# A change to a kernel

A Trainium2 kernel in Tile. Each change is traced through the code before it is run; then its result is given, and at the end why.

## The inputs

From the reference program:

~~~python
D_MODEL = 1024
BATCH = 1
SEQ = 1024
DEPTH = 1
DEC_BATCH = 1
DEC_SEQ = 32
PAST_LEN = 512
CHUNK = 64
H_A = 4
DK_A = 128
DV_A = 256
GATE_RANK = 16
GATE_TAU = 16.0
H_B = 8
HD_B = 64
BAND_CHUNKS = 8
REL_CLIP = 128
D_FF = 2816
CONV_W = 3
PLE_DIM = 256
EPS = 1e-6
QK_A = H_A * DK_A
V_A = H_A * DV_A
W_B = H_B * HD_B
REACH = BAND_CHUNKS * CHUNK
IN_SIZES = (QK_A, QK_A, V_A, V_A, GATE_RANK, W_B, W_B, W_B, D_MODEL, D_MODEL)
N_IN = sum(IN_SIZES)
kernel_name = 'hybrid_gla_chunkband_stream_step'
_drawn_inputs = setup_inputs
def setup_inputs(seed: int = 0) -> dict:
    key = jax.random.key(seed)
    ks = iter(jax.random.split(key, 32))
    nrm = lambda shape, scale: scale * jax.random.normal(next(ks), shape, jnp.float32)
    gain = lambda shape: 1.0 + nrm(shape, 0.01)
    lc = min(REACH, PAST_LEN)
    return {
        'x_prompt': nrm((BATCH, SEQ, D_MODEL), 1.0),
        'x_sample': nrm((DEC_BATCH, DEC_SEQ, D_MODEL), 1.0),
        'cache_attn_k': nrm((DEPTH, DEC_BATCH, lc, H_B, HD_B), 1.0),
        'cache_attn_v': nrm((DEPTH, DEC_BATCH, lc, H_B, HD_B), 1.0),
        'state_gla': nrm((DEPTH, DEC_BATCH, H_A, DK_A, DV_A), 1.0),
        'state_conv': nrm((DEPTH, DEC_BATCH, CONV_W - 1, D_FF), 1.0),
        'p_prompt': nrm((DEPTH, BATCH, SEQ, PLE_DIM), 1.0),
        'p_sample': nrm((DEPTH, DEC_BATCH, DEC_SEQ, PLE_DIM), 1.0),
        'g_pre_mix': gain((DEPTH, D_MODEL)),
        'w_in': nrm((DEPTH, D_MODEL, N_IN), D_MODEL ** -0.5),
        'w_a2': nrm((DEPTH, GATE_RANK, QK_A), GATE_RANK ** -0.5),
        'b_a2': nrm((DEPTH, QK_A), 0.1),
        'g_gla': gain((DEPTH, V_A)),
        'rel_bias': nrm((DEPTH, H_B, 2 * REL_CLIP + 1), 0.1),
        'w_br_a': nrm((DEPTH, V_A, D_MODEL), V_A ** -0.5),
        'w_br_b': nrm((DEPTH, W_B, D_MODEL), W_B ** -0.5),
        'w_out': nrm((DEPTH, D_MODEL, D_MODEL), D_MODEL ** -0.5),
        'g_post_mix': gain((DEPTH, D_MODEL)),
        'g_pre_ffn': gain((DEPTH, D_MODEL)),
        'w_up': nrm((DEPTH, D_MODEL, 2 * D_FF), D_MODEL ** -0.5),
        'conv_w': nrm((DEPTH, CONV_W, D_FF), CONV_W ** -0.5),
        'conv_b': nrm((DEPTH, D_FF), 0.02),
        'w_down': nrm((DEPTH, D_FF, D_MODEL), D_FF ** -0.5),
        'g_post_ffn': gain((DEPTH, D_MODEL)),
        'g_pre_ple': gain((DEPTH, D_MODEL)),
        'w_ple_gate': nrm((DEPTH, D_MODEL, D_MODEL), D_MODEL ** -0.5),
        'w_ple': nrm((DEPTH, PLE_DIM, D_MODEL), PLE_DIM ** -0.5),
        'g_post_ple': gain((DEPTH, D_MODEL)),
    }
def setup_inputs(seed=0):
    import zlib
    import numpy as np
    out = dict(_drawn_inputs(seed))
    spreads = {}
    factors = {'g_pre_mix': 3.649,
     'g_gla': 36.903,
     'rel_bias': 19.592,
     'g_post_mix': 35.787,
     'g_pre_ffn': 32.343,
     'conv_b': 21.021,
     'g_post_ffn': 196.482,
     'g_pre_ple': 193.336,
     'g_post_ple': 200.0,
     'cache_attn_k': 8.0,
     'cache_attn_v': 8.0,
     'state_conv': 4.205}
    for name, (base, spread) in spreads.items():
        noise = np.random.default_rng([zlib.crc32(name.encode()), seed]).standard_normal(out[name].shape)
        drawn = base * np.exp(spread * noise) if base else spread * noise
        out[name] = __import__('jax').numpy.asarray(drawn.astype(out[name].dtype))
    for name, factor in factors.items():
        out[name] = (out[name] * factor).astype(out[name].dtype)
    return out
~~~

## The kernel

This version passes the check below. Parts that the changes do not touch are left out, as marked.

~~~python
import contextlib
import numpy as np
import concourse.bass as bass
import concourse.bacc as bacc
import concourse.tile as tile
from concourse import mybir
from concourse.bass_utils import run_bass_kernel_spmd
from concourse.masks import make_identity
F32 = mybir.dt.float32
F32R = mybir.dt.float32r
U8 = mybir.dt.uint8
AF = mybir.ActivationFunctionType
ALU = mybir.AluOpType
P = 128
D = 1024
KT = 8
NP = 1024
NS = 32
T = NP + NS
# ... lines 20 to 23 left out
FT = 22
# ... lines 25 to 36 left out
EVB = 5
# ... lines 38 to 84 left out
UP_PLAIN = 4
WS_ENG = (0, 0, 0, 0)
# ... lines 87 to 93 left out
def emit(tc, a):
    nc = tc.nc
    ve, ac, po, pe, dma = nc.vector, nc.scalar, nc.gpsimd, nc.tensor, nc.sync
    uid = [0]
    E3 = (ve, ac, po)
# ... lines 99 to 101 left out
    def pool(name, bufs=1, side="left"):
        return tc.alloc_tile_pool(name=name, bufs=bufs, side=side, reuse_waits="tile")
    def tl(p, shape, dt=F32, tag=None, bufs=None):
        tag = tag or nm("t")
        kw = {} if bufs is None else {"bufs": bufs}
        return p.tile(list(shape), dt, name=nm(tag), tag=tag, **kw)
    psum = tc.alloc_tile_pool(name="psum", bufs=1, space=bass.MemoryType.PSUM, reuse_waits="tile")
    banks = list(PS_BAND)
    dram = tc.alloc_tile_pool(name="dram", bufs=1, space=bass.MemoryType.DRAM)
# ... lines 111 to 114 left out
    def repsum(spec):
        nonlocal psum
        psum.release()
        psum = tc.alloc_tile_pool(name=nm("psum"), bufs=1, space=bass.MemoryType.PSUM, reuse_waits="tile")
        banks[:] = spec
    def ps_mm():
        return tl(psum, [P, 512], tag="mm", bufs=banks[0])
    def ps_two():
        return tl(psum, [P, 2, 512], tag="two", bufs=banks[2])
    def ps_one():
        return tl(psum, [P, 512], tag="one", bufs=banks[1])
    cst = pool("cst")
    wp = pool("wp")
    ev = pool("ev")
    def evt():
        return tl(ev, [P, T], tag="ev", bufs=EVB)
    vec = tl(cst, [P, N_VEC], tag="vec")
    onesM = tl(cst, [P, P], tag="onesM")
    po.memset(onesM, 1.0 / D)
    onesH = tl(cst, [P, P], tag="onesH")
    po.memset(onesH, 1.0 / 256)
    ones = {}
    for key, t in (("D", onesM), ("H", onesH)):
        ones[key] = tl(cst, [P, P], F32R, tag="ones" + key + "r")
        ac.activation(ones[key], t, AF.Copy)
# ... lines 140 to 146 left out
    def rstd(s, rows=P):
        c, a = next((c, a) for c, (a, b) in enumerate(CHUNKS) if a <= s.start and s.stop <= b)
# ... lines 149 to 153 left out
    def raw_weight(dt=F32):
        return tl(wp, [P, 2, T // 2], dt, tag="raw", bufs=2).rearrange("p j t -> p (j t)")[:, : KT * P].rearrange("p (k c) -> p k c", c=P)
    def weights(src, eng=po, parts=1):
        raw = raw_weight()
        n = KT // parts
        for i in range(0, KT, n):
            dma.dma_start(raw[:, i : i + n], src[:, i : i + n])
        n = min(n, KT // 2)
        hi, lo = [], []
        with tc.high_priority():
            for i in range(0, KT, n):
                if i % (KT // 2) == 0:
                    hi.append(tl(wp, [P, KT // 2, P], F32R, tag="whi", bufs=4))
                    lo.append(tl(wp, [P, KT // 2, P], F32R, tag="wlo", bufs=4))
                b, d = slice(i, i + n), slice(i % 4, i % 4 + n)
                ac.activation(hi[-1][:, d], raw[:, b], AF.Copy)
                eng.tensor_tensor(lo[-1][:, d], raw[:, b], hi[-1][:, d], op=ALU.subtract)
        return hi, lo
    def passes(src, count, eng):
        kept = {}
        order = list(range(count))
        while True:
            for i, n in enumerate(order):
# ... lines 177 to 179 left out
                for m in order[: max(0, i - 1)]:
                    kept.pop(m, None)
            order = order[-2:] + order[-3::-1]
    def product(ps, hi, lo, blocks, xh, xl, first=True, last=True):
        n = len(blocks)
        for i, (b, kt) in enumerate(blocks):
            h, l = hi[b // 4][:, b % 4], lo[b // 4][:, b % 4]
# ... lines 187 to 189 left out
    def split_hi_lo(hi, lo, src):
        ac.activation(hi, src, AF.Copy)
        ve.tensor_tensor(lo, src, hi, op=ALU.subtract)
    def log_exp():
        tc.keep_in_program_order(ac.preload_act_table_set("natural_log_exp_and_others"))
    def inv_rms(out, acc, sel, tmp, nb=2, more=(), split=False):
        n = acc.shape[-1]
        ps = ps_one()[:, :n]
# ... lines 198 to 205 left out
        else:
            for i, t in enumerate((acc, *more)):
# ... lines 208 to 211 left out
        ac.activation(y0, y0, AF.Exp, scale=-0.5)
        ve.tensor_tensor(t, y0, y0, op=ALU.mult)
        ve.scalar_tensor_tensor(t, t, -0.5, ps, op0=ALU.mult, op1=ALU.mult)
        ve.scalar_tensor_tensor(out, t, 1.5, y0, op0=ALU.add, op1=ALU.mult)
    def sum_squares(acc, i, src, eps_term, tmp, add=ve):
# ... lines 217 to 226 left out
    d_pl = tl(dram, [8, P, T], tag="d_pl")
# ... lines 228 to 251 left out
    for n in range(KT):
        hi, lo = wple[n // 4]
        z = evt()
        for c in range(NC):
            s = chunk(c)
            ps = ps_mm()[:, : s.stop - s.start]
            product(ps, hi, lo, [(2 * (n % 4) + k, k) for k in range(2)], lambda k: ph[:, k, s], lambda k: pl[:, k, s])
# ... lines 259 to 266 left out
    for kt in range(KT):
# ... lines 268 to 271 left out
        if kt % 2:
            po.tensor_tensor(q, x, x, op=ALU.mult)
# ... lines 274 to 277 left out
        elif kt > 1:
            ve.tensor_tensor(accx, accx, x, op=ALU.add)
    import contextlib
    def hpri(f):
        return tc.high_priority() if f else contextlib.nullcontext()
    log_exp()
    for c in range(NC):
        s = chunk(c)
        inv_rms(rstd(s), accx[:, s], "D", st, split=NS_START)
    st.release()
    pp.release()
    HT, HC, HK = T // 2, T // 4, KT // 2
    FH = FT // 2
    wd = a["w_down"]
    d_s = tl(dram, [4, KT // 2, P, FH, P], tag="d_s")
    PIECES = ((0, 4), (4, 8), (8, FH))
    def down_sums():
        def step(d, src, j):
            if src[0] == "sum":
                x = d_s[src[1], j]
# ... lines 298 to 306 stand in the diff
            for d, src in group:
                for j in range(KT // 2):
                    step(d, src, j)
                    yield
            have.update(d for d, src in group)
    sums_left = down_sums()
    def project(n, evac):
        next(sums_left, None)
        hi, lo = weights(a["w_in"][n])
        for c in range(NC):
            s = chunk(c)
            ps = ps_mm()[:, : s.stop - s.start]
            product(ps, hi, lo, [(k, k) for k in range(KT)], lambda k: xh[:, k, s], lambda k: xl[:, k, s])
            with tc.high_priority():
                evac(ps, s)
    def to_tile(t):
        return lambda ps, s: ve.tensor_tensor(t[:, s], ps, rstd(s), op=ALU.mult)
    ap = pool("ap")
    d_alr = tl(dram, [80, T], F32R, tag="d_alr")
    alr = evt()[:16]
# ... lines 327 to 334 left out
        ps = ps_mm()[:48, : s.stop - s.start]
# ... lines 336 to 341 left out
    ast = tl(ev, [P, T], F32R, tag="ev", bufs=EVB)[:80]
    po.memset(ast.bitcast(F32), 0.0)
# ... lines 344 to 346 left out
    po.dma_start(d_alr, ast)
    ap.release()
    d_ob = tl(dram, [4, P, T], tag="d_ob")
    bp = pool("bp")
    def band_project(hp):
        split = [[tl(bp, [P, w], F32R, tag=f"{x}{hd}") for x, w in (("qs", T), ("kh", T + 512), ("kl", T + 512))] for hd in range(2)]
        kf, qf, vf = evt(), evt(), evt()
# ... lines 354 to 374 left out
        ps = ps_one()
# ... lines 376 to 381 left out
    def band_head(hp, hd, qf, kf, kc, split, vs, ob, sums):
# ... lines 383 to 387 left out
        for part, src in ((slice(0, T), kf), (slice(T, T + 512), kc)):
            ac.activation(kh[r, part], src[r], AF.Copy)
            E3[KLL].tensor_tensor(kl[r, part], src[r], kh[r, part], op=ALU.subtract)
# ... lines 391 to 397 left out
        po.memset(bias[64:128, NS : NS + 64], NEG)
        po.memset(bias[0:64, NS + 576 : NS + 640], NEG)
        def probs(q0, nq, k0, w, b0):
# ... lines 401 to 415 left out
            with hp_if(HPF & 4):
                ac.activation(s, s, AF.Exp, scale=-1.0, bias=sm[:nq], accum_out=sums[:nq, q0 // P : q0 // P + 1])
            return s
        def transposed(parts, nq, out):
            tp = ps_one()
            for i, (s, k0, n) in enumerate(parts):
# ... lines 422 to 431 left out
        def pair(t):
# ... lines 433 to 449 left out
            def third():
# ... lines 451 to 454 left out
                for i, (k, j0, j1) in enumerate(work):
# ... lines 456 to 479 left out
    d_ga = tl(dram, [8, P, T], tag="d_ga")
    d_gb = tl(dram, [8, P, T], tag="d_gb")
    todo_gates = [(n, w, d) for n in range(8) for w, d in ((GA0, d_ga), (GB0, d_gb))]
    def gates(cnt):
        for n, w0, dst in todo_gates[:cnt]:
            g = evt()
            project(w0 + n, to_tile(g))
            ac.activation(g, g, AF.Sigmoid)
            dma.dma_start(dst[n], g)
        del todo_gates[:cnt]
    d_inv = tl(dram, [4, 2, 9 * P], tag="d_inv")
    for hp in range(4):
        qf, kf, kc, split, vs = band_project(hp)
        ob = evt()
        if PSL and hp == 3:
            repsum(PSL)
        sums = [tl(bp, [P, 9], tag="sums", bufs=2) for hd in range(2)]
        work = []
        for hd in range(2):
            po.memset(sums[hd], 1.0)
            work += band_head(hp, hd, qf, kf, kc, split[hd], vs, ob, sums[hd])
# ... lines 501 to 507 left out
        ps = ps_one()
        for hd in range(2):
            ve.reciprocal(sums[hd], sums[hd])
            pe.transpose(ps[:9, hd * P : hd * P + P], sums[hd], ident)
# ... lines 512 to 514 left out
        if NORM == 1:
            rb = evt()
# ... lines 517 to 524 left out
    d_oa = tl(dram, [8, P, T], tag="d_oa")
    d_sr = tl(dram, [8, P, T], tag="d_sr")
# ... lines 527 to 529 left out
    def constants():
# ... lines 531 to 533 left out
        for l in range(7):
            m = 1 << l
            mf = tl(gp, [P, 64], tag="mf", bufs=2)
            po.memset(mf, 1.0)
            v = mf.rearrange("p (n m) -> p n m", m=m)
            pat = [[-2 * m, 64 // m], [0, m]]
            po.affine_select(out=v, in_=v, pattern=pat, compare_op=ALU.is_ge, fill=0.0, base=0, channel_multiplier=1)
            pat = [[2 * m, 64 // m], [0, m]]
            po.affine_select(out=v, in_=v, pattern=pat, compare_op=ALU.is_ge, fill=0.0, base=m - 1, channel_multiplier=-1)
# ... lines 543 to 545 left out
        for i in range(2):
            scores.append(tl(gp, [P, P], tag=f"scores{i}"))
            po.memset(scores[i], 0.0)
        scores_s = tl(gp, [NS, NS], tag="scores_s")
        po.memset(scores_s, 0.0)
# ... lines 551 to 553 left out
    def gla_project(h):
# ... lines 555 to 558 left out
        for part in (ORD0 if h == 0 else ORD):
            if part == "q":
                project(Q0 + h, lambda ps, s: ve.scalar_tensor_tensor(q[:, s], ps, float(P ** -0.5), rstd(s), op0=ALU.mult, op1=ALU.mult))
            elif part == "k":
                project(K0 + h, to_tile(k))
            elif part == "r":
                gla_rest(h)
            elif part == "v":
                vf.append(evt())
# ... lines 568 to 579 left out
    def gla_rest(h):
        for j in range(2):
            r = evt()
# ... lines 583 to 585 left out
    def gla_head(h, q, k, vt):
        nonlocal wa2
        b = tl(gp, [P, T], tag="b", bufs=B_BUFS)
        ua, ub, alr = evt(), evt(), tl(ev, [P, T], F32R, tag="ev", bufs=EVB)[:80]
        if wa2 is None:
            wa2 = tl(gp, [80, 512], F32R, tag="wa2")
            raw = tl(gp, [80, 512], tag="wa2f")
            po.memset(raw, 0.0)
            for i in range(0, 80, 32):
                dma.dma_start(raw[i : i + 16], a["w_a2"])
            ac.activation(wa2, raw, AF.Copy)
            ve.tensor_tensor(wa2[64:80], raw[64:80], wa2[64:80], op=ALU.subtract)
        po.dma_start(alr, d_alr)
# ... lines 599 to 604 left out
        ac.activation(ua, ua, AF.Exp, scale=-1.0)
        ac.activation(ua, ua, AF.Ln, bias=1.0)
# ... lines 607 to 614 left out
        ac.activation(qo, qo, AF.Exp, scale=1.0 / TAU)
# ... lines 616 to 711 left out
    for kt in range(4):
        t = evt()
        dma.dma_start(t, d_ob[kt])
        if NORM == 2:
            rb = evt()
# ... lines 717 to 720 left out
    d_tb = tl(dram, [8, P, T], tag="d_tb")
    for n2 in range(4):
        hi, lo = weights(a["w_br_b"][n2])
        for i in range(2):
            n = 2 * n2 + i
            g = evt()
            dma.dma_start(g, d_gb[n])
            for c in range(NC):
                s = chunk(c)
                ps = ps_mm()[:, : s.stop - s.start]
                product(ps, hi, lo, [(4 * i + k, k) for k in range(4)], lambda k: bh[:, k, s], lambda k: bl[:, k, s])
                ve.tensor_tensor(g[:, s], ps, g[:, s], op=ALU.mult)
            dma.dma_start(d_tb[n], g)
    bo.release()
    gp.release()
    psum.release()
    psum = tc.alloc_tile_pool(name="psum_wide", bufs=1, space=bass.MemoryType.PSUM, reuse_waits="tile")
    banks[:] = [MODE, 8 - MODE, 0]
    op = pool("op")
    oa = [[tl(op, [P, T], F32R, tag=f"oa{kt}{x}") for x in "hl"] for kt in range(KT)]
    for kt in range(KT):
        t = evt()
        for c in ((None,) if kt < 6 else range(NC)):
# ... lines 744 to 749 stand in the diff
    for n in range(KT):
        hi, lo = weights(a["w_br_a"][n])
        g, t = evt(), evt()
        dma.dma_start(g, d_ga[n])
        dma.dma_start(t, d_tb[n])
        for c in range(NC):
            s = chunk(c)
            ps = ps_mm()[:, : s.stop - s.start]
            product(ps, hi, lo, [(k, k) for k in range(KT)], lambda k: oa[k][0][:, s], lambda k: oa[k][1][:, s])
# ... lines 759 to 764 stand in the diff
    d_hn = tl(dram, [8, P, T], tag="d_hn")
    hh, hl = mh, ml
    zp = pool("zp", side="right")
    wo = pool("wo", side="right")
    def split_into(p, src, n, eng=ve):
        raw = raw_weight()
        dma.dma_start(raw, src)
        hi, lo = [], []
        for b in (slice(0, KT // 2), slice(KT // 2, KT)):
            hi.append(tl(p, [P, KT // 2, P], F32R, tag="ahi", bufs=n))
            lo.append(tl(p, [P, KT // 2, P], F32R, tag="alo", bufs=n))
            ac.activation(hi[-1], raw[:, b], AF.Copy)
            eng.tensor_tensor(lo[-1], raw[:, b], hi[-1], op=ALU.subtract)
        return hi, lo
    def pairs(t):
        return [t[:, k : k + 2] for k in range(0, KT, 2)]
    def newton(out, ps, tmp):
        y, t = [tl(tmp, [P, CW], tag=n, bufs=1) for n in ("y0", "y1")]
        ac.activation(y, ps, AF.Ln)
        ac.activation(y, y, AF.Exp, scale=-0.5)
        ve.tensor_tensor(t, y, y, op=ALU.mult)
        ve.scalar_tensor_tensor(t, t, -0.5, ps, op0=ALU.mult, op1=ALU.mult)
        ve.scalar_tensor_tensor(out, t, 1.5, y, op0=ALU.add, op1=ALU.mult)
# ... lines 788 to 804 left out
    def norm_steps(tmp, c, z, acc, g, resid, keep, g_next, dst, spill=None):
# ... lines 806 to 837 left out
        for i in range(KT // 2):
# ... lines 839 to 844 left out
            po.dma_start(both(keep, i), zs[i])
# ... lines 846 to 856 left out
        for i in range(KT // 2):
            times(i, g_next, rstd(s))
            if spill is not None:
                po.dma_start(both(spill, i), zs[i])
# ... lines 861 to 882 left out
    for c in range(NC):
# ... lines 884 to 886 left out
        for n in range(KT):
            hi, lo = wout[n]
            ps = ps_mm()
            product(ps[:, :CW], hi, lo, [(k, k) for k in range(KT)], lambda k: mh[:, k, s], lambda k: ml[:, k, s])
# ... lines 891 to 902 left out
    one, two = slice(0, HT), slice(HT, T)
    d_b = tl(dram, [8 * FH, P, HT], tag="d_b")
# ... lines 905 to 907 left out
    def up_buffers(f):
        gx = tl(fp, [P, GW], tag="gx", bufs=3)
        av = tl(fp, [P, T], tag="av", bufs=3)
        po.memset(gx[:, 0:2], 0.0)
        po.tensor_copy(gx[:, NP + 2 : NP + 4], convst[:, f])
        return gx, av
    def activate(f, gx, av):
# ... lines 915 to 920 left out
        po.tensor_copy(convo[:, f, 0:2], gx[:, NP : NP + 2])
        po.tensor_copy(convo[:, f, 2:4], gx[:, GW - 2 : GW])
# ... lines 923 to 926 left out
        for d, x in ((B11, one), (B12, two)) if f % 2 == 0 else ((B21, one), (B22, two)):
            po.dma_start(d[i], av[:, x])
    def row_sums(i, tile):
        x, y = tile(), tile()
        for t, k, d in ((x, 0, B12), (x, 1, B11), (y, 0, B22), (y, 1, B21)):
            po.dma_start(t[:, k], d[i])
        yield
        for o, p, q, op, d in ((x[:, 1], x[:, 1], x[:, 0], ALU.subtract, T1), (x[:, 0], x[:, 0], y[:, 0], ALU.subtract, T3),
                               (y[:, 0], y[:, 0], x[:, 1], ALU.add, T2), (y[:, 1], y[:, 1], y[:, 0], ALU.subtract, T4)):
            ve.tensor_tensor(o, p, q, op=op)
            po.dma_start(d[i], o)
            yield
    def hn_tile():
        return tl(sp, [P, 2, HT], tag="hn", bufs=2)
    def plain_out(gx, av, j, s, ps):
        if j:
            ac.activation(av[:, s], ps, AF.Copy)
        elif s.stop <= NP:
# ... lines 945 to 949 left out
    def up_one(f):
        gx, av = up_buffers(f)
        for j in range(2):
            hi, lo = weights(a["w_up"][f + FT * (1 - j)], ve)
            for c in range(NC):
                s = chunk(c)
                ps = ps_mm()[:, : s.stop - s.start]
                product(ps, hi, lo, [(k, k) for k in range(KT)], lambda k: hh[:, k, s], lambda k: hl[:, k, s])
                plain_out(gx, av, j, s, ps)
        return gx, av
    def up_plain():
        bufs = {}
        steps = [(f, j, c) for cs in ((0, 1), (2,)) for f in range(3) for j in range(2) for c in cs]
        for i, (f, j, c) in enumerate(steps):
# ... lines 964 to 968 left out
            hi, lo = wup[f, j]
            product(ps, hi, lo, [(k, k) for k in range(KT)], lambda k: hh[:, k, s], lambda k: hl[:, k, s])
            if i < 9:
                norm_part(UP_STEPS[i])
            elif i >= 11:
# ... lines 974 to 982 left out
    def quarter_rows(k):
# ... lines 984 to 986 left out
        return b[0][:, one], b[0][:, two], b[1][:, one], b[1][:, two]
# ... lines 988 to 990 left out
        ve.tensor_tensor(l, t, h, op=ALU.subtract)
    def quarter_sums():
        for n in ("t1", "t2"):
            XS[n] = [tl(sp, [P, HK, HT], F32R, tag=n + x) for x in "hl"]
        for k in range(HK):
            b11, b12, b21, b22 = quarter_rows(k)
            t1, t2 = [tl(sp, [P, HT], tag="xs", bufs=2) for i in range(2)]
            ve.tensor_tensor(t1, b12, b11, op=ALU.subtract)
            ve.tensor_tensor(t2, b22, t1, op=ALU.subtract)
            quarter_split("t1", k, t1)
# ... lines 1001 to 1009 left out
    def quarter_last():
        XS["b11"] = [t[:, up1, one] for t in (hh, hl)]
        XS["b21"] = [t[:, up2, one] for t in (hh, hl)]
        XS["b22"] = [t[:, up2, two] for t in (hh, hl)]
        XS["t4"] = [t[:, up1, two] for t in (hh, hl)]
# ... lines 1015 to 1022 left out
    def up_strassen(f, ahead=None):
        raw = [raw_weight(), raw_weight() if f == UP_PLAIN else tl(sw, [P, KT, P], tag="sraw", bufs=2)]
        for r, n in zip(raw, (f, FT + f)):
            dma.dma_start(r, a["w_up"][n])
        a11, a12, a21, a22 = raw[0][:, up1], raw[0][:, up2], raw[1][:, up1], raw[1][:, up2]
# ... lines 1028 to 1040 left out
        def mul(ps, w, n, first, last):
            x = XS[n]
            for j in range(2):
                s = slice(j * HC, (j + 1) * HC)
                for k in range(HK):
                    st, sp_ = first and k == 0, last and k == HK - 1
                    pe.matmul(ps[:, j, :HC], w[0][:, k], x[0][:, k, s], start=st, stop=False, skip_group_check=True)
                    pe.matmul(ps[:, j, :HC], w[0][:, k], x[1][:, k, s], start=False, stop=False, skip_group_check=True)
                    pe.matmul(ps[:, j, :HC], w[1][:, k], x[0][:, k, s], start=False, stop=sp_, skip_group_check=True)
            muls[0] += 1
            if f in ROW_JOBS and muls[0] > 2:
                next(ROW_JOBS[f], None)
# ... lines 1053 to 1057 left out
        c11, c12, c21 = v2(av[:, one]), v2(av[:, two]), v2(gx[:, 2 : 2 + HT])
# ... lines 1059 to 1065 left out
        if f == FT - 1:
            W = {"a11": weight(a11, 0), "a22": weight(a22, 0)}
            s1 = plus(a21, a22, ALU.add, 0)
            s2 = plus(s1, a11, ALU.subtract, 0)
            X, Y, Z, V, U = [ps_pair() for i in range(5)]
            X_, Y_, Z_, V_, U_ = [t[:, :, :HC] for t in (X, Y, Z, V, U)]
            mul(X, W["a11"], "b11", True, True)
            W["s4"] = weight(plus(a12, s2, ALU.subtract, 0), 0)
            ac.activation(p1, X_, AF.Copy)
            mul(Y, W["a22"], "t4", True, True)
            W["a12"] = weight(a12, 0)
            ac.activation(c21, Y_, AF.Copy)
            mul(Z, W["s4"], "b22", True, True)
            W["s2"] = weight(s2, 0)
            ac.activation(c12, Z_, AF.Copy)
            ahead(3)
            mul(X, W["a12"], "b21", False, True)
            W["s1"] = weight(s1, 0)
            ac.activation(c11, X_, AF.Copy)
            ahead(4)
            mul(V, W["s2"], "t2", True, True)
# ... lines 1087 to 1097 stand in the diff
                last_quarter(q, U)
            return gx, av, rest
        X = ps_pair()
        X_ = X[:, :, :HC]
        mul(X, weight(a11, WL_ENG[0]), "b11", True, True)
        ac.activation(p1, X_, AF.Copy)
        s1 = plus(a21, a22, ALU.add, WS_ENG[0])
        s2 = plus(s1, a11, ALU.subtract, WS_ENG[1])
        Y = ps_pair()
        Y_ = Y[:, :, :HC]
        mul(Y, weight(s2, WL_ENG[1]), "t2", True, True)
        ve.tensor_tensor(c12, p1, Y_, op=ALU.add)
        Z = ps_pair()
        Z_ = Z[:, :, :HC]
        mul(Z, weight(s1, WL_ENG[2]), "t1", True, True)
        ve.tensor_tensor(q, p1, Z_, op=ALU.add)
        mul(X, weight(a12, WL_ENG[3]), "b21", False, True)
        ac.activation(c11, X_, AF.Copy)
        s3 = plus(a11, a21, ALU.subtract, WS_ENG[2])
        mul(Y, weight(s3, WL_ENG[4]), "t3", False, True)
        last_quarter(q, Y)
        s4 = plus(a12, s2, ALU.subtract, WS_ENG[3])
        mul(Z, weight(s4, WL_ENG[5]), "b22", False, True)
        ve.tensor_tensor(c12, c12, Z_, op=ALU.add)
        mul(Y, weight(a22, WL_ENG[6]), "t4", False, True)
        ve.tensor_tensor(c21, p1, Y_, op=ALU.add)
        activate(f, gx, av)
    def ps_pair():
        return tl(psum, [P, 2, 512], tag="two", bufs=banks[2])
# ... lines 1127 to 1152 left out
    def load_entry(e, tile=None):
        n = min(2, 7 * FH - 2 * e)
        raws[e] = (tile or raw_tile)(), n
        po.dma_start(raws[e][0][:, :n], d_b[2 * e : 2 * e + n].rearrange("k p t -> p k t"))
# ... lines 1157 to 1161 left out
    def split_entry(e):
        raw, n = raws.pop(e)
        dst = ents[e] = entry()
        ac.activation(dst[0][:, :n], raw[:, :n], AF.Copy)
        ve.tensor_tensor(dst[1][:, :n], raw[:, :n], dst[0][:, :n], op=ALU.subtract)
    def split_weights(u, eng=ve):
        raw = raws.pop(("w", u))
        pool_, h_, l_, nb = (wp, "whi", "wlo", 4) if u % 2 == 0 else (up, "dhi", "dlo", 3)
        got = []
        for r, (k0, k1) in zip(raw, PIECES):
            m = k1 - k0
            h, l = [tl(pool_, [P, KT // 2, P], F32R, tag=t, bufs=nb)[:, :m] for t in (h_, l_)]
            ac.activation(h, r, AF.Copy)
            eng.tensor_tensor(l, r, h, op=ALU.subtract)
            got += [(h[:, k], l[:, k]) for k in range(m)]
        units[u] = got
    order = tc.manual_schedule(engines={mybir.EngineType.PE, mybir.EngineType.DVE, mybir.EngineType.Activation})
    order.__enter__()
    def first_rows():
        w0 = source(*UNITS[0])
        first = [raw_weight(), raw_weight()]
# ... lines 1183 to 1196 stand in the diff
        load_entry(e, hn_tile)
    last_up = up_strassen(FT - 1, ahead)
    order.__exit__(None, None, None)
    psum.release()
    psum = tc.alloc_tile_pool(name="psum_down", bufs=1, space=bass.MemoryType.PSUM, reuse_waits="tile")
    sw.release()
    sp.release()
    up = pool("up", side="right")
    more = tl(up, [P, 2, 2, HT], F32R, tag="u", bufs=1)
    def load_weights(u):
        raw = tl(up, [P, FH, P], tag="draw", bufs=2)
        dma.dma_start(raw, source(*UNITS[u]))
        raws["w", u] = [raw[:, k0:k1] for k0, k1 in PIECES]
    spare = [[tl(up, [P, KT // 2, P], F32R, tag=t, bufs=3) for t in ("dhi", "dlo")]]
    load_weights(1)
    spare += [tl(up, [P, HT], tag="y0", bufs=1)]
    def raw_tile():
        return tl(up, [P, 2, HT], tag="uraw", bufs=3)
    def acc_tile():
        return tl(np_, [P, 2, HT], tag="acc", bufs=2)
    def rs_tile():
        return tl(np_, [P, HT], tag="rs", bufs=2)
    def y_tiles(dt=F32):
        return [tl(p, [P, HT], dt, tag=t, bufs=1) for p, t in ((up, "y0"), (np_, "y1"))]
# ... lines 1221 to 1227 stand in the diff
        q, j = UNITS[u]
        fresh = q in (0, 2, 3, 5) or (q == 6 and j == 3)
        if fresh:
            flow[j] = chain(j)
        ps = flow[j]
        got = units.pop(u)
        for k in range(FH):
            r = FH * q + k
            xh, xl = [t[:, r % 2] for t in ents[r // 2]]
            h, l = got[k]
            for c in range(2):
                o, s = ps[:, c, :HC], slice(c * HC, (c + 1) * HC)
# ... lines 1240 to 1247 stand in the diff
    def evac(u):
        q, j = UNITS[u]
        v = raws.pop(("ps", u))[:, :, :HC]
        n1, n2 = 2 * j, 2 * j + 1
        if q == 0:
            ac.activation(z4(n1, two), v, AF.Copy)
        elif q == 1:
            ac.activation(z4(n1, one), v, AF.Copy)
        elif q == 2:
            ve.tensor_tensor(z4(n1, two), z4(n1, two), v, op=ALU.subtract)
        elif q in (3, 4):
            ve.tensor_tensor(z4(n2, two if q == 3 else one), v, z4(n1, two), op=ALU.subtract)
        elif q == 5:
            ve.tensor_tensor(z4(n2, two), z4(n2, two), v, op=ALU.subtract)
            if j == 3:
                ve.tensor_tensor(z4(n1, two), z4(n1, two), v, op=ALU.add)
        else:
            ve.tensor_tensor(z4(n1, two), z4(n1, two), v, op=ALU.add)
    waiting = {}
    def square(acc, i, src, sq=None):
# ... lines 1268 to 1275 left out
    def settle(acc):
        if id(acc) in waiting:
            i, sq = waiting.pop(id(acc))
# ... lines 1279 to 1290 left out
    def sum_mm(hl_):
        ps = chain(3)
        n = hl_[0].shape[-1]
        for c in range(n // HC):
            for i, t in enumerate(hl_):
# ... lines 1296 to 1304 left out
        ac.activation(y, y, AF.Exp, scale=-0.5)
        ve.tensor_tensor(t, y, y, op=ALU.mult)
        ve.scalar_tensor_tensor(t, t, -0.5, ps, op0=ALU.mult, op1=ALU.mult)
        ve.scalar_tensor_tensor(o, t, 1.5, y, op0=ALU.add, op1=ALU.mult)
        return out
    def rows2(d, i, s):
        return d[2 * i : 2 * i + 2, :, s].rearrange("k p t -> p k t")
    def residual(i, s):
        r = res_tile()[:, :, : s.stop - s.start]
        dma.dma_start(r, rows2(d_x1, i, s))
        return r
    def scaled(i, s, g, rs):
        for n in (2 * i, 2 * i + 1):
            ve.scalar_tensor_tensor(z[:, n, s], z[:, n, s], col(g + n), rs, op0=ALU.mult, op1=ALU.mult)
        return z[:, 2 * i : 2 * i + 2, s]
    def joined(i, s, rs, res):
        zz = scaled(i, s, G_POST_FFN, rs)
        ve.tensor_tensor(zz, zz, res, op=ALU.add)
        po.dma_start(rows2(a["y"], i, s), zz)
        return zz
    def operand(i, s, rs, dst):
        zz = scaled(i, s, G_PRE_PLE, rs)
        ac.activation(dst[0], zz, AF.Copy)
# ... lines 1328 to 1343 stand in the diff
        down_slots.setdefault(u, []).append((f, x))
    need = [-(-FH * (q + 1) // 2) for q in range(7)]
    for q in range(6):
        new = list(range(need[q], need[q + 1]))
        early, late = new[:3], new[3:]
        for v in range(4):
            u = 4 * q + v
            mine = [early[v]] if v < 3 else late
            for e in mine:
                if v < 3:
                    at(u, split_entry, e)
                else:
                    at(u, split_entry, e)
    fetch = [None] + [e for u in range(24) for f, x in down_slots.get(u, ()) for e in x]
    def n_total(key, acc):
        kv[key] = total(kv[acc])
    def n_sum(key):
        kv[key] = sum_mm(kv[key])
    def n_inv(key):
        kv[key] = inverse(kv[key])
    def h_square(key, i, s, sq=True):
        if i == 0:
            kv[key] = acc_tile()[:, :, : s.stop - s.start]
        square(kv[key], i, z[:, 2 * i : 2 * i + 2, s])
    def n_load(key, i, s):
        kv[key, "res", i] = residual(i, s)
    def n_join(key, i, s, sq=True):
        joined(i, s, kv[key], kv.pop((key, "res", i)))
    def n_oper(key, i, s, es, c):
        if c == 0:
            es.append(entry())
        w = s.stop - s.start
        operand(i, s, kv[key], [t[:, :, c : c + w] for t in es[i]])
    for j in range(4):
        at(17 + j, h_square, "a1", j, one)
# ... lines 1379 to 1406 stand in the diff
    activate(FT - 1, *last_up[:2])
    dma.dma_start(a["o_conv"], convo)
    fp.release()
    np_ = pool("np")
    z = tl(np_, [P, KT, T], tag="z", bufs=1)
    last_rows = row_sums(FH - 1, res_tile)
    nxt = 9
# ... lines 1414 to 1424 stand in the diff
        for f, x in down_slots.get(u, ()):
            f(*x)
            if f is split_entry and nxt < need[6]:
                load_entry(nxt)
                nxt += 1
    GLOADS = (*range(KT), 4, 3, 2, 5, 0, 1, 6, 7)
    plan = [("one", n) for n in range(KT)]
    plan += [("g3", n) for n in (5, 6, 7, 4, 3, 2)] + [("g4", n) for n in (4, 3, 2, 5)]
    plan += [("g3", 0), ("g4", 0), ("g3", 1), ("g4", 1), ("g4", 6), ("g4", 7)]
    wgate, users = {}, {}
    held, used = {}, []
    last_use = []
    for g, (_, n) in enumerate(plan):
        if n not in held or held[n] < len(last_use) - 3:
            held[n] = len(last_use)
            assert GLOADS[held[n]] == n
            last_use.append(g)
        users[g] = held[n]
        last_use[held[n]] = g
    gnext = [0]
    def gate_weights():
# ... lines 1446 to 1450 left out
        for b in (slice(0, KT // 2), slice(KT // 2, KT)):
            h, l = [tl(pool_, [P, KT // 2, P], F32R, tag=t, bufs=nb) for t in (h_, l_)]
            dma.dma_start(h.bitcast(F32), d_g[n, 0, :, b])
            dma.dma_start(l.bitcast(F32), d_g[n, 1, :, b])
# ... lines 1455 to 1458 left out
    def gate_tile(ps, n, es, c0, w, mid=None):
        got = wgate[users[n]]
        for k in range(KT):
            h, l = got[k]
            xh, xl = [t[:, k % 2] for t in es[k // 2]]
            for c in range(w // HC):
                o, s = ps[:, c, :HC], slice(c0 + c * HC, c0 + (c + 1) * HC)
# ... lines 1466 to 1468 left out
            if mid and k == 2:
                mid()
    def g_begin(key, i, s):
        w = s.stop - s.start
        t = raw_tile()[:, :, :w]
        dma.dma_start(t, rows2(d_pl, i, s))
        kv[key, i] = t
    def sig_tile(w):
        n = kv["sigs"] = kv.get("sigs", -1) + 1
        t = tl(up, [P, FH, P], tag="draw", bufs=2).rearrange("p k c -> p (k c)")[:, : 2 * HT].rearrange("p (k t) -> p k t", k=2) if n % 4 < 2 else tl(wp, [P, 2, HT], tag="raw", bufs=2)
        return t[:, :, :w]
    def g_sig1(n):
        i = n // 2
        if n % 2 == 0:
            kv["s1", i] = sig_tile(HT)
        sg = kv["s1", i][:, n % 2].rearrange("p (j c) -> p j c", c=HC)
        ac.activation(sg, kv.pop(("ps", "one", n))[:, :, :HC], AF.Sigmoid)
    def g_mult(key, i, s, sg):
        t = kv.pop((key, i))
        zz = z[:, 2 * i : 2 * i + 2, s]
        ve.tensor_tensor(zz, t, sg, op=ALU.mult)
        n = kv[key, "n"] = kv.get((key, "n"), -1) + 1
        if n == 0:
            kv[key] = acc_tile()[:, :, : s.stop - s.start]
# ... lines 1493 to 1505 stand in the diff
    def half(key, i, s, c):
        joined(i, s, kv[key][:, c : c + HC], kv.pop((key, "res", i, c)))
    def half_load(key, i, s, c):
        kv[key, "res", i, c] = residual(i, s)
    def gains(i, s):
        for n in (2 * i, 2 * i + 1):
            ac.activation(z[:, n, s], z[:, n, s], AF.Copy, scale=col(G_POST_PLE + n))
    def y_load(i):
        kv["y", i] = res_tile()[:, :, :HC]
        dma.dma_start(kv["y", i], rows2(a["y"], i, four))
    on(0, evac, 27)
    on(0, h_square, "a3", 3, two)
    on(0, n_total, "r3", "a3")
    mids[1] = n_sum, "r3"
    on(0, half_load, "r3", 0, three, 0)
    on(0, half_load, "r3", 1, three, 0)
    for n in range(KT):
        on(n + 1, g_sig1, n)
    on(1, n_inv, "r3")
    for i in range(4):
        on(2 + i // 2, half, "r3", i, three, 0)
        on(2 + i // 2, half_load, "r3", (i + 2) % 4, three if i < 2 else four, 0 if i < 2 else HC)
        on(2 + i // 2, h_square, "a4", i, three)
    on(3, n_total, "r4", "a4")
    on(4, half, "r3", 0, four, HC)
    on(4, half_load, "r3", 2, four, HC)
    mids[4] = n_sum, "r4"
    on(4, n_inv, "r4")
    on(4, h_square, "a6", 0, four)
    for i in range(4):
        on(5, n_oper, "r4", i, three, E2, 0)
    for i in range(1, 4):
        on(6, half, "r3", i, four, HC)
        if i == 1:
# ... lines 1540 to 1573 stand in the diff
    on(20, final, "f1", 3, one)
    on(20, gains, 2, four)
# ... lines 1576 to 1586 stand in the diff
    def g_single(n):
        zz = z[:, n, four]
        sg = kv["s7"][:, n % 2]
        ac.activation(sg, kv["ps", "g4", 3][:, n % 2, :HC], AF.Sigmoid)
        ve.tensor_tensor(zz, kv["g4", 3][:, n % 2], sg, op=ALU.mult)
        ve.tensor_tensor(sg, zz, zz, op=ALU.mult)
    for g, (part, n) in enumerate(plan):
# ... lines 1594 to 1604 stand in the diff
        for f, x in sched.get(g, ()):
            f(*x)
    kv["s7"] = sig_tile(HC)
    g_single(6)
    ac.activation(z[:, 6, four], z[:, 6, four], AF.Copy, scale=col(G_POST_PLE + 6))
    acc = kv["g4"]
# ... lines 1611 to 1624 stand in the diff
        ve.tensor_tensor(zz, zz, rs.unsqueeze(1).to_broadcast([P, 2, HC]), op=ALU.mult)
        if i < 2:
            po.dma_start(rows2(a["y"], i, four), zz, accum_op=ALU.add)
        else:
            ve.tensor_tensor(zz, zz, kv["y", i], op=ALU.add)
            dma.dma_start(rows2(a["y"], i, four), zz)
    order.__exit__(None, None, None)
    np_.release()
    up.release()
    mp.release()
    wp.release()
    cst.release()
    dram.release()
    psum.release()
def _slabs(w, cols):
    k = w.shape[0]
    out = np.stack([w[:, c : c + P].reshape(k // P, P, P).transpose(1, 0, 2) for c in cols])
    return np.ascontiguousarray(out)
def _packed(s, per):
    n, p, k, c = s.shape
    return np.ascontiguousarray(s.reshape(n // per, per, p, k, c).transpose(0, 2, 1, 3, 4).reshape(n // per, p, per * k, c))
def _tiles(v):
    return v.reshape(-1, P).T
def kernel(**inputs):
# ... lines 1649 to 1664 left out
    arr["w_ple_gate"] = _slabs(i["w_ple_gate"][0], tiles8)
# ... lines 1666 to 1676 left out
    at = np.concatenate([np.arange(512, 512 + NS), np.arange(640)])
    at = np.clip(512 + np.arange(P)[:, None] - at[None, :], -128, 128) + 128
    arr["rel"] = np.ascontiguousarray(i["rel_bias"][0][:, at])
# ... lines 1680 to 1706 left out
~~~

## The check

Each version is built for the chip and then run in the instruction-level simulator with its race detector on. The run must end, and the outputs must be finite and agree with the reference within bounds. A version can fail by a data race, a semaphore race, a deadlock, NaN or inf, wrong values, a read of memory that it has not written, or a refusal by the build. The simulator fills memory that was never written with NaN and refuses most reads of bytes that still belong to an earlier tile. Tile gives a tile its slot at its first write; tiles of one tag take their slots in the order in which the code first writes them, while other ready work may be reordered; a deadlock over slots is found when the kernel is built.

## Change 1, to the kernel above

~~~diff
--- before.py
+++ after.py
@@ -298,9 +298,9 @@
             else:
                 x = wd[2 * j + src[1], :, src[2]]
             if d in have:
-                po.dma_start(d_s[d, j], x, accum_op=ALU.add)
+                tc.keep_in_program_order(po.dma_start(d_s[d, j], x, accum_op=ALU.add))
             else:
-                dma.dma_start(d_s[d, j], x)
+                tc.keep_in_program_order(dma.dma_start(d_s[d, j], x))
         have = set()
         for group in (((0, ("w", 0, 0)), (1, ("w", 1, 0))), ((0, ("w", 1, 0)), (1, ("w", 1, 1))), ((2, ("sum", 0)),),
                       ((2, ("w", 1, 1)),), ((3, ("sum", 2)),), ((3, ("w", 0, 1)),)):
@@ -744,6 +744,15 @@
             s = slice(0, T) if c is None else chunk(c)
             dma.dma_start(t[:, s], d_oa[kt, :, s])
             split_hi_lo(oa[kt][0][:, s], oa[kt][1][:, s], t[:, s])
+    d_g = tl(dram, [KT, 2, P, KT, P], tag="d_g")
+    def presplit(n):
+        raw, hi = evt(), tl(ev, [P, T], F32R, tag="ev", bufs=EVB)
+        raw, hi = raw[:, : KT * P], hi[:, : KT * P]
+        dma.dma_start(raw.rearrange("p (k c) -> p k c", c=P), a["w_ple_gate"][n])
+        ac.activation(hi, raw, AF.Copy)
+        ve.tensor_tensor(raw.bitcast(F32R), raw, hi, op=ALU.subtract)
+        dma.dma_start(d_g[n, 0].rearrange("p k c -> p (k c)"), hi.bitcast(F32))
+        dma.dma_start(d_g[n, 1].rearrange("p k c -> p (k c)"), raw)
     mp = pool("mp", side="right")
     mh = tl(mp, [P, KT, T], F32R, tag="mh")
     ml = tl(mp, [P, KT, T], F32R, tag="ml")
@@ -759,6 +768,7 @@
             ve.tensor_tensor(g[:, s], ps, g[:, s], op=ALU.mult)
             ve.tensor_tensor(g[:, s], g[:, s], t[:, s], op=ALU.add)
             split_hi_lo(mh[:, n, s], ml[:, n, s], g[:, s])
+        presplit(n)
     op.release()
     ev.release()
     d_x1 = tl(dram, [8, P, T], tag="d_x1")
@@ -1087,11 +1097,11 @@
             W["s3"] = weight(plus(a11, a21, ALU.subtract, 0), 0)
             ve.tensor_tensor(q, p1, V_, op=ALU.add)
             ve.tensor_tensor(c12, c12, q, op=ALU.add)
+            mul(U, W["s1"], "t1", True, True)
             ahead(5)
-            mul(U, W["s1"], "t1", True, True)
-            ahead(6)
             ve.tensor_tensor(c12, c12, U_, op=ALU.add)
             mul(V, W["s3"], "t3", False, True)
+            ahead(6)
             def rest():
                 ve.tensor_tensor(q, p1, V_, op=ALU.add)
                 ve.tensor_tensor(c21, c21, q, op=ALU.add)
@@ -1183,14 +1193,17 @@
         dma.dma_start(first[0], w0[:, :KT])
         dma.dma_start(first[1][:, : FH - KT], w0[:, KT:])
         raws["w", 0] = first[0][:, :4], first[0][:, 4:8], first[1][:, : FH - KT]
-        split_weights(0)
     def ahead(m):
         if m == 3:
             first_rows()
-        if m > 2:
+        if m < 5:
             split_entry(m - 3)
-        if m < 5:
             load_entry(m - 1, hn_tile)
+        elif m == 5:
+            split_entry(2)
+        else:
+            split_weights(0)
+            split_entry(3)
     def source(q, j):
         return (wd[2 * j, :, 0], wd[2 * j, :, 1], d_s[2, j], d_s[0, j], wd[2 * j + 1, :, 1], d_s[1, j], d_s[3, j])[q]
     for e in range(2):
@@ -1221,7 +1234,8 @@
     def res_tile():
         return tl(np_, [P, 2, HT], tag="pr0", bufs=2)
     def chain(j):
-        return tl(psum, [P, 2, 512], tag="two" if j < 3 else "aux", bufs=3 if j < 3 else 1)
+        return tl(psum, [P, 2, 512], tag=("c0", "c1", "c2", "aux")[j], bufs=1)
+    places = [chain(j) for j in (3, 2, 0, 1)]
     def mm(ps, w, x, st, sp_):
         pe.matmul(ps, w, x, start=st, stop=sp_, skip_group_check=True)
     def down_unit(u, mid=None):
@@ -1240,8 +1254,8 @@
                 mm(o, h, xh[:, s], fresh and k == 0, False)
                 mm(o, h, xl[:, s], False, False)
                 mm(o, l, xh[:, s], False, k == FH - 1)
-            if mid and k == 3:
-                mid()
+            if mid and k == mid[0]:
+                mid[1]()
         raws["ps", u] = ps
     def z4(n, s):
         return z[:, n, s].rearrange("p (j c) -> p j c", c=HC)
@@ -1328,16 +1342,6 @@
         ve.tensor_tensor(dst[1], zz, dst[0], op=ALU.subtract)
     three, four = slice(HT, HT + HC), slice(HT + HC, T)
     E1, E2 = [], []
-    d_g = tl(dram, [KT, 2, P, KT, P], tag="d_g")
-    def presplit(n):
-        raw = raw_weight()
-        dma.dma_start(raw, a["w_ple_gate"][n])
-        hi = raw_weight(F32R)
-        ac.activation(hi, raw, AF.Copy)
-        lo = raw.bitcast(F32R)
-        ve.tensor_tensor(lo, raw, hi, op=ALU.subtract)
-        dma.dma_start(d_g[n, 0], hi.bitcast(F32))
-        dma.dma_start(d_g[n, 1], raw)
     kv = {}
     down_slots = {}
     def at(u, f, *x):
@@ -1379,28 +1383,26 @@
     at(20, n_total, "r1", "a1")
     at(21, n_inv, "r1")
     for i in range(4):
-        at(19 + i if i < 2 else 20 + i, n_load, "r1", i, one)
-    for i, u in enumerate((22, 22, 23, 23)):
+        at(19 + i if i < 2 else 19 + i, n_load, "r1", i, one)
+    for i, u in enumerate((21, 22, 22, 23)):
         at(u, n_join, "r1", i, one)
         at(u, h_square, "a2", i, one)
-    at(23, n_total, "r2", "a2")
-    at(24, n_inv, "r2")
-    for i, u in enumerate((25, 26, 26, 27)):
+    at(24, n_total, "r2", "a2")
+    at(25, n_inv, "r2")
+    for i, u in enumerate((26, 26, 26, 27)):
         at(u, n_oper, "r2", i, one, E1, 0)
     for j in range(3):
         at(25 + j, h_square, "a3", j, two)
-    for n in range(KT):
-        at(2 + 2 * n, presplit, n)
-    MID = {21: lambda: n_sum("r1"), 24: lambda: n_sum("r2")}
+    MID = {21: (0, lambda: n_sum("r1")), 25: (3, lambda: n_sum("r2"))}
     for e in range(4, 7):
         load_entry(e)
     order = tc.manual_schedule(engines={mybir.EngineType.PE, mybir.EngineType.DVE, mybir.EngineType.Activation})
     order.__enter__()
     split_entry(4)
     load_entry(7)
-    last_up[2]()
     split_entry(5)
     load_entry(8)
+    last_up[2]()
     slots.append((more[:, :, 0], more[:, :, 1]))
     down_unit(0)
     split_weights(1)
@@ -1414,11 +1416,12 @@
     for u in range(len(UNITS)):
         if u:
             down_unit(u, MID.get(u))
-            evac(u - 1)
         if u + 2 < len(UNITS):
             load_weights(u + 2)
         if 0 < u < len(UNITS) - 1:
             split_weights(u + 1, po if u + 1 >= 20 else ve)
+        if u:
+            evac(u - 1)
         if u in (1, 2):
             for i in range(1 if u == 1 else 4):
                 next(last_rows)
@@ -1493,13 +1496,17 @@
         square(kv[key], n, zz, sg)
     def g_one(i):
         g_mult("g1", i, one, kv.pop(("s1", i)))
+    def g_sig(key, i):
+        kv["s", key, i] = sig_tile(HC)
+        ac.activation(kv["s", key, i], kv.pop(("ps", key, i))[:, :, :HC], AF.Sigmoid)
     def g_pair(key, i, s):
-        sg = sig_tile(HC)
-        ac.activation(sg, kv.pop(("ps", key, i))[:, :, :HC], AF.Sigmoid)
-        g_mult(key, i, s, sg)
+        g_mult(key, i, s, kv.pop(("s", key, i)))
     def final(key, i, s):
         zz = scaled(i, s, G_POST_PLE, kv[key])
         po.dma_start(rows2(a["y"], i, s), zz, accum_op=ALU.add)
+    def gate_sums():
+        kv["sums"] = kv.get("sums", -1) + 1
+        return chain(kv["sums"] % 3)
     sched, mids = {}, {}
     def on(g, f, *x):
         sched.setdefault(g, []).append((f, x))
@@ -1540,34 +1547,40 @@
             on(6, half_load, "r3", 3, four, HC)
         on(6, h_square, "a6", i, four)
     on(7, n_total, "r5", "a6")
-    on(6, g_begin, "g1", 0, one)
-    on(6, g_begin, "g1", 1, one)
+    on(2, g_begin, "g1", 0, one)
+    on(5, g_one, 0)
+    on(5, g_begin, "g1", 1, one)
     mids[8] = n_sum, "r5"
     on(8, n_inv, "r5")
     for i in range(4):
         on(9 if i < 2 else 10, n_oper, "r5", i, four, E2, HC)
-    on(8, g_begin, "g1", 2, one)
-    on(10, g_one, 0)
-    on(10, g_begin, "g3", 3, three)
+    on(7, g_one, 1)
+    on(7, g_begin, "g1", 2, one)
+    on(8, g_begin, "g1", 3, one)
+    on(9, g_begin, "g3", 3, three)
+    on(10, g_sig, "g3", 3)
+    on(11, g_sig, "g3", 2)
+    on(11, g_one, 2)
+    on(11, g_begin, "g3", 2, three)
     on(11, g_pair, "g3", 3, three)
-    on(11, g_one, 1)
-    on(11, g_begin, "g3", 2, three)
-    on(12, g_pair, "g3", 2, three)
-    on(12, g_one, 2)
-    on(12, g_begin, "g1", 3, one)
+    on(12, g_one, 3)
     on(12, g_begin, "g3", 1, three)
-    on(13, g_one, 3)
+    on(13, g_sig, "g3", 1)
+    on(13, g_pair, "g3", 2, three)
+    on(13, n_total, "f1", "g1")
     on(14, g_pair, "g3", 1, three)
-    on(14, n_total, "f1", "g1")
     on(14, g_begin, "g4", 1, four)
     mids[16] = n_sum, "f1"
+    on(16, g_sig, "g4", 1)
     on(16, n_inv, "f1")
     on(16, g_begin, "g4", 2, four)
+    on(17, g_sig, "g4", 2)
+    on(17, g_pair, "g4", 1, four)
     on(17, final, "f1", 0, one)
-    on(17, g_pair, "g4", 1, four)
     on(17, g_begin, "g3", 0, three)
     on(18, final, "f1", 1, one)
     on(18, g_pair, "g4", 2, four)
+    on(19, g_sig, "g3", 0)
     on(18, g_begin, "g4", 0, four)
     on(19, final, "f1", 2, one)
     on(19, gains, 1, four)
@@ -1576,11 +1589,10 @@
     on(20, g_begin, "g4", 3, four)
     on(20, g_pair, "g3", 0, three)
     on(20, n_total, "f3", "g3")
+    on(21, g_sig, "g4", 0)
     on(21, g_pair, "g4", 0, four)
     on(21, gains, 0, four)
     on(22, n_inv, "f3")
-    on(22, final, "f3", 0, three)
-    on(22, final, "f3", 1, three)
     on(21, y_load, 2)
     on(21, y_load, 3)
     mids[22] = n_sum, "f3"
@@ -1594,11 +1606,11 @@
         mid = mids.get(g)
         call = (lambda m=mid: m[0](*m[1:])) if mid else None
         if part == "one":
-            ps = kv["ps", part, n] = tl(psum, [P, 2, 512], tag="two", bufs=3)
+            ps = kv["ps", part, n] = gate_sums()
             gate_tile(ps, g, E1, 0, HT, call)
         else:
             if ("ps", part, n // 2) not in kv:
-                kv["ps", part, n // 2] = tl(psum, [P, 2, 512], tag="two", bufs=3)
+                kv["ps", part, n // 2] = gate_sums()
             gate_tile(kv["ps", part, n // 2][:, n % 2 : n % 2 + 1], g, E2, 0 if part == "g3" else HC, HC, call)
         while gnext[0] < len(GLOADS) and last_use[gnext[0] - 3] <= g:
             gate_weights()
@@ -1611,14 +1623,15 @@
     settle(acc)
     ve.tensor_tensor(acc[:, 0], acc[:, 0], acc[:, 1], op=ALU.add)
     ve.tensor_tensor(acc[:, 0], acc[:, 0], kv["s7"][:, 0], op=ALU.add)
-    final("f3", 2, three)
+    final("f3", 0, three)
     g_single(7)
     log_exp()
     ps = chain(3)[:, :1, :HC]
     pe.matmul(ps, onesM, acc[:, 0], start=True, stop=False)
     pe.matmul(ps, onesM, kv["s7"][:, 1], start=False, stop=True)
     ac.activation(z[:, 7, four], z[:, 7, four], AF.Copy, scale=col(G_POST_PLE + 7))
-    final("f3", 3, three)
+    for i in range(1, 4):
+        final("f3", i, three)
     rs = inverse(ps)
     for i in range(4):
         zz = z[:, 2 * i : 2 * i + 2, four]
~~~

### Trace

**Step 1. The hunks in order.**
- `down_sums`: both stores into `d_s` are wrapped in `tc.keep_in_program_order`.
- `presplit` and `d_g` move up to the `w_br_a` loop. They take two tiles of tag "ev" in place of two of tag "raw".
- Last Strassen column: `mul(U, ...)` moves before `ahead(5)`, and `ahead(6)` moves after `mul(V, W["s3"], ...)`.
- `ahead`: `split_weights(0)` moves from m = 3 to m = 6.
- `chain`: tags c0, c1, c2 and aux with one buffer each. `places` names four tiles in the order aux, c2, c0, c1.
- `down_unit`: `mid` becomes a pair (k, function).
- Down schedule: r1 loads and joins, the r2 total and both sums move. `last_up[2]()` goes after `split_entry(5)`. `evac(u - 1)` goes after `split_weights`.
- Gate phase: `g_pair` is split into `g_sig` and `g_pair`. `gate_sums` rotates c0 to c2. Many `on(...)` slots move.
- Tail: `final("f3", 0..3)` is all placed at the end.

**Step 2. Does the moved `presplit` fit and produce `d_g`?** `raw[:, : KT * P]` takes 1024 of the 1056 columns of an "ev" tile. Each trip of n uses g, t, raw and hi, four tiles against EVB = 5. For n = 0, `dma.dma_start(raw..., a["w_ple_gate"][n])` writes raw, `ac.activation(hi, raw, AF.Copy)` writes hi, and the subtract rewrites raw in place at unchanged offsets. Both are then stored to `d_g[n, 0]` and `d_g[n, 1]`. `gate_weights` reads `d_g[n, 0, :, b]` and `d_g[n, 1, :, b]`, all written for n = 0..7 by this loop. This closes at `presplit(n)` inside `for n in range(KT)`.

**Step 3. Are the entries and weights of `ahead` still all made?** m = 3 gives `first_rows`, split 0, load 2. m = 4 gives split 1, load 3. m = 5 gives split 2. m = 6 gives `split_weights(0)` and split 3. The set is unchanged, and `raws["w", 0]` is set at m = 3 before its pop at m = 6. The three "whi" tiles now come after every matmul of the column has been issued, so they wait only for earlier PE work. How `weight` takes its slots is left out.

**Step 4. Can `last_up[2]()` come later?** `rest` reads V and U from the released PSUM pool. It still stands before `down_unit(0)`, the first PE write to the new pool, and before `activate(FT - 1, ...)`. Where p1 and q live is left out, so whether `split_entry(5)` needs their bytes cannot be judged.

**Step 5. Do one-buffer chains stall the down units?** Unit u = 4q + j. At q = 2, j = 0 (u = 8), `flow[0] = chain(0)` needs `evac(4)`, placed in trip 5. At u = 23, aux needs `evac(19)`, placed in trip 20, and the r1 sum of trip 21, read by `n_inv` at 21. At u = 27, aux needs `n_inv` r2 at 25. The r2 sum at 25 needs `evac(23)`, placed in trip 24. Every release precedes its reuse.

**Step 6. r1 order.** The a1 squares sit at 17..20, each after its `evac` in the same trip. The total is at 20, the sum at 21 with k = 0, and `n_inv` at 21 is listed ahead of `n_join` 0 at 21. Loads are at 19, 20, 21, 22 and joins at 21, 22, 22, 23, so each load is listed before its join. With two "pr0" slots, load 2 waits for join 0 and load 3 for join 1. Neither join depends on those loads, so no cycle forms.

**Step 7. Is each `g_sig` after both halves of its sums?** The plan by index:
- 0..7 are "one".
- 8..13 are g3 with 5, 6, 7, 4, 3, 2.
- 14..17 are g4 with 4, 3, 2, 5.
- 18 is g3,0; 19 is g4,0; 20 is g3,1; 21 is g4,1; 22 is g4,6; 23 is g4,7.

Each pair n // 2 that has a `g_sig` is complete at these indices:
- g3 pair 3 at 10; `g_sig` at 10.
- g3 pair 2 at 11; `g_sig` at 11.
- g3 pair 1 at 13; `g_sig` at 13.
- g4 pair 1 at 16; `g_sig` at 16.
- g4 pair 2 at 17; `g_sig` at 17.
- g4 pair 0 at 21; `g_sig` at 21.
- g3 pair 0 at 20, but the line is `on(19, g_sig, "g3", 0)`.

That one is a trip early. The former code did sigmoid and multiply together in `g_pair` at 20.

**Step 8. What trip 19 reads.** Sum tiles so far: eight for "one" (#0..7), #8 and #9 at g = 8 and 9, #10 at 12, #11 at 14, #12 at 15, and #13 at 18. 13 % 3 = 1, so g3 pair 0 is a new tile of c1. At g = 18, `gate_tile(kv["ps", part, n // 2][:, n % 2 : n % 2 + 1], ...)` with n = 0 writes only half 0, one bank. Half 1 would be written by n = 1 at g = 20.

At 19, `ac.activation(kv["s", key, i], kv.pop(("ps", key, i))[:, :, :HC], AF.Sigmoid)` reads both halves. Half 1 is 264 columns of a second bank that this tile has not written. The bank was last filled by tile #10, g3 pair 1. No semaphore can repair this, because the writer is not yet in the program.

**Step 9. What follows.** The pop removes the key, so g = 20 finds `("ps", part, n // 2) not in kv` and takes another tile for n = 1, which nothing reads. Row block 1 of part three would get a gate from stale sums in any case. The read at 19 comes first.

**Step 10. Remaining places, briefly.** `g_begin` holds at most three "uraw" tiles: at trip 9 they are g1 2, g1 3 and g3 3, and trip 11 runs `g_one` 2 before its new begin. `g_one` 0 at 5 follows both halves of its sigmoid at 1 and 2. `g_one` 3 at 12 follows 7 and 8. The body of `square` is left out, so the release of the sigmoid tiles through `settle` is only partly visible. The "f3" finals stay after `n_inv` at 22.

**Step 11. Weighing.** The unseen lines behind steps 4 and 10 leave a possible stall, but nothing printed shows one. The read in step 8 is certain on every schedule, since the pop at 19 sends the second half's matmuls, which come later in the program, to another tile. The Trainium skill's PSUM page says that PSUM data and bits persist until something overwrites them, so on the chip the values would be stale. The simulator refuses most reads of bytes that still belong to an earlier tile, and this sigmoid's read is taken to be one of them. The forecast is a refused read of the unwritten half of the g3 pair 0 sums.

Verdict before the run: it reads memory that it has not written, or goes out of bounds (chance of passing: 4 in 100).

### Result

The version read memory that it had not written, or went out of bounds.

~~~text
RuntimeError: Attempt to read data for psum tensor c1_3074_21134 (id: 801) accessed memory that's potentially conflicting with
  - c1_3041_20907 (line 107, 
~~~

## Trying a fix

Steps 7 and 8 found this. The refused PSUM read is of c1_3074_21134 (id 801), a tag c1 tile, matching sum tile #13. The bytes conflict with c1_3041_20907, likely #10. The message is cut after "line 107,". The repair must put the `g_sig` of g3 pair 0 in trip 20.

~~~diff
--- before.py
+++ after.py
@@ -1581,5 +1581,5 @@
     on(18, final, "f1", 1, one)
     on(18, g_pair, "g4", 2, four)
-    on(19, g_sig, "g3", 0)
+    on(20, g_sig, "g3", 0)
     on(18, g_begin, "g4", 0, four)
     on(19, final, "f1", 2, one)
~~~

At trip 20 both halves are written before the scheduled calls run, and the new line is still registered before `g_pair` of the same trip. The key now survives, so no extra sum tile is taken: #14 is c2 at 19 and #15 is c0 at 22, whose earlier user is read by 17. The order of `sig_tile` calls is unchanged. The remaining risk is a fault this read hid, in the left-out `square` and `settle` lines or the moved down schedule. Chance of passing: 85 in 100.

The patched version passed the check.

The run confirms that moving this one call removes the refused read and that no fault hidden behind it fails the check; the patched version was not run on a chip. The patch cures the fault: the sigmoid now follows both halves, and the n = 1 sums are no longer stranded in another tile. It gives up only the one-trip lead of this sigmoid over its `g_pair`; the rest of the change stands.

## Why change 1 failed

The deciding rule is the checker's, in the message: it refuses most reads of bytes that still belong to an earlier tile, and this sigmoid's read is one of them. In the kernel before the change, sigmoid and multiply stood together in `g_pair`, called at 20 after both halves.

A chip would be harmed (not run): by the code, block 1's gate would come from pair 1's sums.

The trace in hindsight. The forecast was right, and for the real cause. Steps 7 and 8 decided it, by the plan indices set beside each `g_sig` trip and the count of the sums tiles.

Step 4 (homes of p1 and q), the `weight` slots of step 3 and the `square` body of step 10 rested on left-out lines. The patched version keeps those lines and differs only in the trip of one sigmoid, so under this check they hide no deadlock or bad read; that says nothing about a chip. Step 9's stranded tile is a second effect of the same line, and the patched version does not have it.

To carry over. When a fused evacuate-and-use step is split and its parts are rescheduled by trip number, set each evacuation's trip against the last trip that writes any of the bytes it reads, here both halves of the tile. Here one of the seven `g_sig` lines was a trip early.
